# A change to a kernel

A Trainium2 kernel in raw Bass. Each change is traced through the code before it is run; then its result is given, and at the end why.

## The inputs

From the reference program:

~~~python
D_MODEL = 1024
BATCH = 1
SEQ = 256
DEPTH = 1
N_MIXERS = 4
CHUNK = 64
CONV_K = 5
PLE_DIM = 256
GDN_QK_HEADS = 8
GDN_V_HEADS = 16
GDN_HEAD_DIM = 128
GDN_KEY_WIDTH = GDN_QK_HEADS * GDN_HEAD_DIM
GDN_VAL_WIDTH = GDN_V_HEADS * GDN_HEAD_DIM
GDN_CONV_CH = 2 * GDN_KEY_WIDTH + GDN_VAL_WIDTH
GDN_IN = GDN_CONV_CH + GDN_VAL_WIDTH + 4 * GDN_V_HEADS
M2_D_INNER = 2 * D_MODEL
M2_HEAD_DIM = 64
M2_HEADS = M2_D_INNER // M2_HEAD_DIM
M2_GROUPS = 4
M2_HEADS_PER_GROUP = M2_HEADS // M2_GROUPS
M2_STATE = 128
M2_CONV_CH = M2_D_INNER + 2 * M2_GROUPS * M2_STATE
M2_IN = M2_D_INNER + M2_CONV_CH + 2 * M2_HEADS
HG_EXPAND = 128
HG_HEADS = D_MODEL // HG_EXPAND
HG_WIDTH = HG_HEADS * HG_EXPAND
HG_IN = 5 * HG_WIDTH
GLA_HEADS = 4
GLA_KEY_WIDTH = D_MODEL // 2
GLA_VAL_WIDTH = D_MODEL
GLA_K = GLA_KEY_WIDTH // GLA_HEADS
GLA_V = GLA_VAL_WIDTH // GLA_HEADS
GLA_GATE_RANK = 16
GLA_GATE_TEMP = 16.0
GLA_IN = 2 * GLA_KEY_WIDTH + 2 * GLA_VAL_WIDTH + 2 * GLA_GATE_RANK
def setup_inputs(seed=0):
    out = dict(first_inputs(seed))
    for name, value in second_inputs(seed + 1).items():
        if name != "x":
            out[name + "_2"] = value
    return out
def setup_inputs(seed=0):
    import zlib
    import numpy as np
    out = dict(_drawn_inputs(seed))
    spreads = {}
    factors = {'gdn_norm_w': 2.805,
     'moe_b_group': 8.0,
     'moe_b_router': 4.663,
     'e_norm_2': 2.729,
     'e_g_head_2': 4.725,
     'e_s_pool_2': 5.519,
     'o_norm_2': 3.845,
     'o_g_kv_2': 8.0,
     'o_g_q_2': 8.0,
     'o_g_k_2': 8.0}
    for name, (base, spread) in spreads.items():
        noise = np.random.default_rng([zlib.crc32(name.encode()), seed]).standard_normal(out[name].shape)
        drawn = base * np.exp(spread * noise) if base else spread * noise
        out[name] = jnp.asarray(drawn.astype(out[name].dtype))
    for name, factor in factors.items():
        out[name] = (out[name] * factor).astype(out[name].dtype)
    return out
~~~

## The kernel

This version passes the check below. Parts that the changes do not touch are left out, as marked.

~~~python
import numpy as np
import concourse.bass as bass
from concourse import mybir
F32 = mybir.dt.float32
ALU = mybir.AluOpType
ACT = mybir.ActivationFunctionType
AX, AXY = mybir.AxisListType.X, mybir.AxisListType.XY
P = 128
T = 256
NT = T // P
D = 1024
KT = D // P
UC = 256
QKH, VH, HD = 8, 16, 128
REP = VH // QKH
TAPS = 5
EXPERTS, TOPK, HID, GROUPS = 32, 2, 256, 4
EPG = EXPERTS // GROUPS
AH, AD = 4, 256
POOL_WINDOWS = (2, 4, 8, 16)
CH, CD = 16, 64
IH, IDIM = 4, 64
CAP = 32
GRP = 4
STEPS = EXPERTS // GRP
OUT_SLOTS = ((3, 0, 1, 2), (3, 0, 1, 2))
OUT_BANKS = (0, 1, 3, 4)
# ... lines 28 to 30 left out
ALPHA = 2.0 ** 0.25
BIG = 1e30
LEVELS = (1, 2, 4, 8, 16)
NSLOT = 18
TAKEN = -2.0 ** 126
ARENA = 27500
# ... lines 37 to 52 left out
        self.sem, self.base, self.step, self.n = sem, base, step, 0
    def up(self):
        self.n += self.step
        return self.sem, self.step
# ... lines 57 to 59 left out
    def last(self):
        assert self.base + self.n > 0
        return self.sem, self.base + self.n
class Signals:
    def __init__(self, nc):
        self.nc, self.idle, self.lent = nc, {}, []
    def of(self, engine, name, step=1):
        spare = self.idle.setdefault((engine, step), [])
        sem, base = spare.pop(0) if spare else (self.nc.alloc_semaphore(name), 0)
# ... lines 69 to 81 left out
    half = P // 2
# ... lines 83 to 108 left out
        "places": np.tile(np.arange(1, CAP + 1), (P, 1)),
# ... lines 110 to 122 left out
    at, out = 0, {}
# ... lines 124 to 127 left out
class Build:
    def __init__(self, nc, ins, out):
        self.nc, self.ins, self.out = nc, ins, out
        self.signals = Signals(nc)
        self.multiplied = [Signal(nc.alloc_semaphore(f"slot{s}_multiplied"), 0, 1) for s in range(NSLOT)]
        self.arrived = [Signal(nc.alloc_semaphore(f"slot{s}_arrived"), 0, 16) for s in range(NSLOT)]
        self.stored = Signal(nc.alloc_semaphore("output_stored"), 0, 16)
        self.ps = nc.alloc_psum_tensor("ps", [P, 8, 512], F32)
        self.slots = nc.alloc_sbuf_tensor("slots", [P, 6, KT, UC], F32)
        self.warm = nc.alloc_sbuf_tensor("warm", [P, 8], F32)
        self.spill = nc.alloc_sbuf_tensor("spill", [P, 1], mybir.dt.int32)
# ... lines 139 to 141 left out
        self.xt = nc.alloc_sbuf_tensor("xt", [P, KT, T], F32)
# ... lines 143 to 163 left out
    def bank(self, b, n=512, at=0):
        return self.ps[:, b, at:at + n]
    def four(self, b):
        return self.bank(b).rearrange("p (n j) -> p n j", n=4)
    def two(self, b, n=512):
        return self.bank(b, n).rearrange("p (n t) -> p n t", n=2)
    def col(self, k):
        return self.c["columns"][:, k:k + 1]
    def slot(self, s):
        if s < 6:
            return self.slots[:, s]
        if s < NSLOT - 2:
            at = ARENA - (NSLOT - 2 - s) * KT * UC
# ... lines 177 to 182 left out
        SP, filled = self.nc.sync, self.arrived[slot].n // 16
# ... lines 184 to 186 left out
    def project(self, lhs, units, halves, emptied=None, slots=(0, 1, 2, 3), base=0):
        M, groups, done = self.nc.tensor, 4 // halves, []
        for i in range(units // halves):
            cg = i % groups
# ... lines 191 to 204 left out
        M = self.nc.tensor
# ... lines 206 to 214 left out
    def turn_scalar(self, dst, ktiles, banks, turned, kept, scale=None):
        A, n = self.nc.scalar, len(banks)
# ... lines 217 to 225 left out
    def gdn(self):
        al, g, new = self.alloc, Place(), self.signals.of
# ... lines 228 to 261 left out
        g.dm, g.at = (al(n, M8) for n in ("dm", "at"))
# ... lines 263 to 268 left out
        g.step = ((0, 0), (1, 0), (1, 1), (0, 1))
        g.wab_in, g.gate_in, g.common, g.constants, self.x_in = (
            new("SP", n, 16) for n in ("wab_in", "gate_inputs_in", "common_in", "delta_constants_in", "x_in"))
# ... lines 272 to 303 left out
        SP, I = self.nc.sync, self.ins
# ... lines 305 to 358 left out
    def gdn_tensor(self, g):
        M, c, bank, ps = self.nc.tensor, self.c, self.bank, self.ps
        ident, hx, hq = c["ident"], g.halves, g.quarters
# ... lines 362 to 364 left out
        folded = lambda k, cc: self.xt[:, k, tile(cc)]
# ... lines 366 to 514 left out
        for half in range(2):
# ... lines 516 to 539 left out
        M.transpose(self.ps[0:64, 7, 0:P], g.cum[:, :, :, :].rearrange("p c w h -> p (c w h)"), ident).then_inc(
            *g.cum_turned.up())
        for part in range(2):
            project_half(1, 0, part)
        unit_sums(0)
        keys(0)
        for part in range(2):
# ... lines 547 to 553 stand in the diff
                level_y(h, 1)
            if step:
# ... lines 556 to 649 left out
        for cg in range(3):
            self.out_rest(0, cg, 0, 6)
        turn_out(QKH - 1)
        self.out_rest(0, 3, 0, 6)
        M.wait_ge(*self.y_made(2 * QKH))
# ... lines 655 to 670 stand in the diff
        M, s = self.nc.tensor, OUT_SLOTS[1][cg]
        if t == 0 and first == 0:
            M.wait_ge(*self.arrived[s](self.multiplied[s].n + 1))
        for k in range(first, end):
            q = M.matmul(self.out_bank(t, cg), self.yt[:, KT + k, t * P:(t + 1) * P], self.slots[:, s, k, :],
                         start=False, stop=(k == KT - 1), skip_group_check=True)
        if end == KT and t == 0:
            q.then_inc(*self.out_done.up())
        elif end == KT:
            q.then_inc(*self.multiplied[s].up())
    def gdn_scalar(self, g):
        A, bank, two, col, ps, hx = self.nc.scalar, self.bank, self.two, self.col, self.ps, g.halves
# ... lines 683 to 723 left out
        def cross(h):
# ... lines 725 to 727 left out
            for x in range(2):
                for a in range(2):
                    p, w = g.quarters[2 * x + a], a ^ x
                    src = bank(4, 256).rearrange("p (c z i) -> p c z i", c=2, z=4)[p, :, 2 * w:2 * w + 2]
                    q = A.activation(g.W[h % 3][p, :, 2 * w:2 * w + 2, 32 * (1 - a):32 * (2 - a)], src, ACT.Copy,
                                     scale=-1.0)
# ... lines 734 to 738 left out
        def scale_keys(h, n):
# ... lines 740 to 744 left out
            for v in range(REP):
                q = A.activation(g.kk[h % 2][:, n, v, :], g.ktm[:, cc, :], ACT.Copy,
                                 scale=g.rates[:, h, cc, 2 + w, v:v + 1])
            q.then_inc(*g.kk_made.up())
        def decay_state(h, n):
            cc, w = g.step[n]
            A.wait_ge(*g.s_kept(3 * h + n))
            for x in range(2):
                for v in range(REP):
                    q = A.activation(g.Sd[:, w ^ x, v, :], g.S[:, w ^ x, v, :], ACT.Copy,
                                     scale=g.eg[:, x, cc, w ^ x, 2 * h + v:2 * h + v + 1])
            q.then_inc(*g.s_decayed.up())
        def silu(h):
# ... lines 758 to 801 left out
        def keep_v(h):
            A.wait_ge(*g.v_turned(h + 1))
            A.wait_ge(*g.norms(h + 1))
            for cc in range(2):
                q = A.activation(g.vtm[h % 2][:, cc].rearrange("p v e -> p (v e)"), bank(2, 256, cc * 256), ACT.Copy,
                                 scale=g.invk[:, h, cc:cc + 1])
# ... lines 808 to 927 left out
    def gdn_vector(self, g):
        V, bank, ps, hx, c = self.nc.vector, self.bank, self.ps, g.halves, self.c
# ... lines 930 to 933 left out
        wide = lambda n: self.c[n].unsqueeze(1).to_broadcast([P, 2, 256])
# ... lines 935 to 1168 left out
    def moe(self):
        al, g, new = self.alloc, Place(), self.signals.of
        self.top = 0
# ... lines 1172 to 1178 stand in the diff
        g.e1, g.e2, g.o1, g.o2 = (al(n, [P, NT, EPG]) for n in ("e1", "e2", "o1", "o2"))
        g.place, g.rest = al("place", [P, NT, EXPERTS]), al("rest", [P, NT, EXPERTS])
        g.sb, g.sw = (al(n, [P, NT, GRP, CAP]) for n in ("sb", "sw"))
        g.xg = al("xg", [P, KT, P])
        g.sg, g.hm = (al(n, [P, HID]) for n in ("sg", "hm"))
        g.ht, g.swt = al("ht", [P, FT, P]), al("swt", [P, NT, P])
        g.og, g.cr = al("og", [P, D]), al("cr", [P, NT, 1])
        g.pt, g.lnf = al("pt", [P, 2, T]), al("lnf", [P, 2, 2, KT])
        assert self.top <= ARENA - (NSLOT - 8) * KT * UC
        spilled = g.xg[:, :, :].rearrange("p k s -> p (k s)").rearrange("p (z t n) -> p z t n", z=2, t=NT)
        g.sd, g.hd = spilled[:, 0], spilled[:, 1]
        g.hdt = g.og[:, 0:FT * T].rearrange("p (f t) -> p f t", f=FT)
# ... lines 1191 to 1216 stand in the diff
        self.moe_vector(g)
        self.nc.gpsimd.wait_ge(*g.spilled(2))
        self.nc.scalar.wait_ge(*g.spilled(2))
        self.nc.tensor.wait_ge(*g.spilled(2))
        self.nc.sync.wait_ge(*g.spilled(2))
# ... lines 1222 to 1230 left out
        self.moe_end_scalar(g)
        self.moe_end_vector(g)
        self.normed, self.p_embedded = g.normed, g.embedded
    def moe_sync(self, g):
        SP, I = self.nc.sync, self.ins
        SP.wait_ge(*self.y_made(2 * QKH))
        SP.dma_start(g.wr[:, :, :], I["w_route"]).then_inc(*g.loaded.up())
        SP.dma_start(g.br[:, :], I["b_route"].to_broadcast([P, GROUPS + EXPERTS])).then_inc(*g.loaded.up())
        SP.dma_start(g.lnf, I["lnf"]).then_inc(*g.loaded.up())
        SP.dma_start(g.pt[:, :, :], I["pt"]).then_inc(*g.loaded.up())
        for at, name in ((0, "ln_g"), (1, "ln_b")):
            SP.dma_start(g.rows[:, at], I[name][0, 0:1].to_broadcast([P, D])).then_inc(*g.loaded.up())
        self.fill(RING[11], U_MOE + 11)
# ... lines 1244 to 1284 stand in the diff
                                 g.sb[:, t].rearrange("p e s -> p (e s)"), start=(t == 0), stop=(t == NT - 1),
                                 skip_group_check=True)
                if k % 4 == 3:
                    q.then_inc(*(g.gathered_a if k == 3 else g.gathered).up())
        def scatter(i):
            M.wait_ge(*g.og_a(i + 1))
            M.wait_ge(*g.og_v(i + 1))
# ... lines 1292 to 1295 left out
            q.then_inc(*g.scattered.up())
        def arrived(i, j):
            slots = [RING[(12 * i + 4 * j + e) % NSLOT] for e in range(GRP)]
            for s in slots:
                M.wait_ge(*self.arrived[s](self.multiplied[s].n + 1))
# ... lines 1301 to 1306 stand in the diff
                if half == 0:
                    M.wait_ge(*g.xg_a(i + 1))
                    M.wait_ge(*g.xg_v(i + 1))
# ... lines 1310 to 1340 left out
            for b in range(2):
# ... lines 1342 to 1349 left out
                if b == 0:
                    q.then_inc(*g.downed.up())
            g.down.append(self.multiplied[slots[GRP - 1]].last())
        scatter(STEPS - 1)
# ... lines 1354 to 1368 stand in the diff
                A.wait_ge(*g.hm_made(i))
            A.activation(g.sg[:, :], self.bank(2, HID), ACT.Silu).then_inc(*g.silu.up())
            A.wait_ge(*g.sw_turned(i + 1))
            A.activation(g.swt[:, :, :], self.bank(3, T).rearrange("p (t s) -> p t s", t=NT), ACT.Copy).then_inc(
                *g.swt_kept.up())
            if i + 1 < STEPS:
                A.wait_ge(*g.gathered_a(i + 2))
                A.activation(g.xg[:, 0:4], g.half(0), ACT.Copy).then_inc(*g.xg_a.up())
            A.wait_ge(*g.h_turned(i + 1))
            A.activation(g.ht[:, :, :], self.bank(3, 2 * P, 2 * P).rearrange("p (f s) -> p f s", f=2),
                         ACT.Copy).then_inc(*g.ht_kept.up())
            A.wait_ge(*g.downed(i + 1))
            if i > 0:
                A.wait_ge(*g.scattered(i))
# ... lines 1383 to 1396 stand in the diff
        A.wait_ge(*g.var_ln(n))
        A.activation(var, var, ACT.Exp, scale=-0.5).then_inc(*g.var_exp.up())
# ... lines 1399 to 1405 stand in the diff
        q.then_inc(*g.xt_kept.up())
# ... lines 1407 to 1413 stand in the diff
        q.then_inc(*g.xt_kept_v.up())
    def norm_stats(self, g, t):
        V, st = self.nc.vector, g.stats
        for n in range(2):
# ... lines 1418 to 1432 stand in the diff
    def moe_vector(self, g):
        V, c, bank, m = self.nc.vector, self.c, self.bank, g.m
        NG = GROUPS + EXPERTS
        def v(q):
            q.then_inc(*g.step.up())
            V.wait_ge(*g.step.last())
        def first_of(o, x, mx, rank, n):
            v(V.tensor_tensor(o, x, mx.to_broadcast([P, NT, n]), ALU.is_equal))
            v(V.tensor_tensor(o, o, rank, ALU.mult))
# ... lines 1442 to 1519 stand in the diff
                V.wait_ge(*g.sw_turned(i))
            V.tensor_tensor(g.sw[:, :, :, :], g.sb[:, :, :, :], wide(g.combv[:, :, GRP * i:GRP * (i + 1)]),
# ... lines 1522 to 1527 stand in the diff
                V.wait_ge(*g.h_turned(i))
            V.tensor_tensor(g.hm[:, :], g.sg[:, :], bank(2, HID, HID), ALU.mult).then_inc(*g.hm_made.up())
            if i + 1 < STEPS:
                V.wait_ge(*g.gathered(i + 2))
                V.tensor_copy(g.xg[:, 4:8], g.half(1)).then_inc(*g.xg_v.up())
# ... lines 1533 to 1536 left out
    def spill_sync(self, g):
        SP = self.nc.sync
        SP.wait_ge(*g.scattered(STEPS))
        for i in range(EXPERTS):
            if i > 0:
                SP.wait_ge(*g.spill_downed(i))
            for z in range(3):
                unit = U_MOE + 12 * (i // GRP) + 4 * z + i % GRP
# ... lines 1545 to 1550 stand in the diff
                M.wait_ge(*g.spill_made(i))
            for t in range(NT):
# ... lines 1553 to 1563 left out
            for b in range(4):
                for f in range(FT):
                    q = M.matmul(bank(4 + b), g.hdt[:, f, (b // 2) * P:(b // 2 + 1) * P],
                                 g.wb[2][:, f * D + (b % 2) * 512:f * D + (b % 2 + 1) * 512], start=False,
                                 stop=True, skip_group_check=True)
# ... lines 1569 to 1574 stand in the diff
                A.wait_ge(*g.spill_made(i))
            for t in range(NT):
# ... lines 1577 to 1579 left out
            A.activation(g.hdt[:, :, :], self.bank(2).rearrange("p (f t) -> p f t", f=FT), ACT.Copy).then_inc(
                *g.spill_kept.up())
    def spill_vector(self, g):
        V = self.nc.vector
        for i in range(EXPERTS):
            if i > 0:
                V.wait_ge(*g.spill_made(i))
            V.tensor_copy(g.cr[:, :, :], g.rest[:, :, i:i + 1]).then_inc(*g.spill_share.up())
            V.wait_ge(*g.spill_share(i + 1))
            V.wait_ge(*g.spill_silu(i + 1))
            for t in range(NT):
                q = V.scalar_tensor_tensor(g.hd[:, t], self.bank(t, HID, HID), g.cr[:, t], g.sd[:, t],
                                           ALU.mult, ALU.mult)
            q.then_inc(*g.spill_made.up())
    def moe_end_tensor(self, g):
        M, wp = self.nc.tensor, self.flat(4).rearrange("p (f n) -> p f n", f=2)
        M.wait_ge(*g.loaded(6))
        M.wait_ge(*self.arrived[4](self.multiplied[4].n + 1))
        for cg in range(4):
            for t in range(NT):
                for f in range(2):
                    q = M.matmul(self.bank(cg, UC, t * UC), g.pt[:, f, t * P:(t + 1) * P],
                                 wp[:, f, cg * UC:(cg + 1) * UC], start=(f == 0), stop=(f == 1),
                                 skip_group_check=True)
            if cg == 1:
                for t in range(NT):
                    self.norm_tensor(g, 1, t, (4 + 2 * t, 5 + 2 * t))
# ... lines 1607 to 1614 stand in the diff
            self.norm_scalar(g, 1, t)
        for t in range(NT):
            self.norm_kept_scalar(g, 1, t, 4 + 2 * t)
    def moe_end_vector(self, g):
        V = self.nc.vector
        V.wait_ge(*g.scattered(STEPS))
        V.wait_ge(g.spill_over.sem, 1)
        def add(t):
# ... lines 1623 to 1636 left out
    def embed(self):
        al, g, new = self.alloc, Place(), self.signals.of
# ... lines 1639 to 1642 left out
        SP, A, V = self.nc.sync, self.nc.scalar, self.nc.vector
# ... lines 1644 to 1648 left out
        SP = self.nc.sync
# ... lines 1650 to 1652 left out
        g.projected = self.project(self.xt, 4, 1, base=4)
    def embed_scalar(self, g):
        A = self.nc.scalar
        for cg in range(4):
# ... lines 1657 to 1660 left out
        V = self.nc.vector
        for cg in range(4):
# ... lines 1663 to 1671 left out
    def even(self):
        al, g, new = self.alloc, Place(), self.signals.of
# ... lines 1674 to 1678 left out
        g.feat, g.st = al("feat", [P, FEATS]), al("st", [P, 4])
# ... lines 1680 to 1692 left out
        g.loaded = new("SP", "even_inputs_in", 16)
# ... lines 1694 to 1712 left out
        SP, I = self.nc.sync, self.ins
# ... lines 1714 to 1731 left out
    def norm_rows_scalar(self, g, src, sq, width, eps):
        A, st = self.nc.scalar, g.st
# ... lines 1734 to 1741 left out
        M, c, bank = self.nc.tensor, self.c, self.bank
# ... lines 1743 to 1770 left out
        g.projected = self.project(self.xt, 4, 1)
# ... lines 1772 to 1833 left out
        M, done = self.nc.tensor, []
# ... lines 1835 to 1846 left out
        A, bank = self.nc.scalar, self.bank
# ... lines 1848 to 1867 left out
        for cg in range(4):
# ... lines 1869 to 1915 left out
        V, c, bank = self.nc.vector, self.c, self.bank
        def v(q):
            q.then_inc(*g.step.up())
            V.wait_ge(*g.step.last())
# ... lines 1920 to 2000 left out
    def odd(self):
        al, g, new = self.alloc, Place(), self.signals.of
# ... lines 2003 to 2005 left out
        g.wki, g.feat, g.rb, g.st = al("wki", [P, KT, 132]), al("feat", [P, FEATS]), al("rb", [BUCKETS, CH]), al("st", [P, 4])
# ... lines 2007 to 2022 left out
        g.loaded, g.bias_out, g.bias_in = (
            new("SP", n, 16) for n in ("odd_inputs_in", "bias_rows_stored", "bias_tiles_in"))
# ... lines 2025 to 2055 left out
        SP, I = self.nc.sync, self.ins
# ... lines 2057 to 2072 left out
    def odd_tensor(self, g):
        M, c, bank = self.nc.tensor, self.c, self.bank
# ... lines 2075 to 2104 left out
        for t in range(NT):
            S = (t + 1) * P
# ... lines 2107 to 2149 left out
        def logits(n):
            t, i = n // 4, n % 4
            S = (t + 1) * P
            if n == 0:
                M.wait_ge(*g.q_kept(4))
                M.wait_ge(*g.k_kept(4))
            else:
                M.wait_ge(*g.biased(n))
            for j in range(4):
                h = 4 * i + j
                r = slice(CD * (h % 2), CD * (h % 2) + CD)
                q = M.matmul(bank(h % 2, S, (j // 2) * S), g.qT[r, h // 2, t * P:(t + 1) * P],
                             g.kT[r, h // 2, 0:S], start=True, stop=True, skip_group_check=True)
            q.then_inc(*g.logits.up())
# ... lines 2164 to 2257 left out
    def odd_scalar(self, g):
        A, bank = self.nc.scalar, self.bank
# ... lines 2260 to 2273 left out
        for t in range(NT):
            S = (t + 1) * P
# ... lines 2276 to 2346 left out
        A.activation(qn, qn, ACT.Exp, scale=-0.5).then_inc(*g.q_exp.up())
# ... lines 2348 to 2360 left out
    def odd_vector(self, g):
        V, c, bank = self.nc.vector, self.c, self.bank
        def v(q):
            q.then_inc(*g.step.up())
            V.wait_ge(*g.step.last())
# ... lines 2366 to 2370 left out
        for t in range(NT):
            S = (t + 1) * P
# ... lines 2373 to 2470 left out
    def odd_gpsimd(self, g):
        G = self.nc.gpsimd
        G.wait_ge(*g.bias_in(2))
        for t in range(NT):
            S = (t + 1) * P
# ... lines 2476 to 2484 left out
    A = {}
# ... lines 2486 to 2496 left out
    wide = lambda w: w.reshape(2, P, D).transpose(1, 0, 2).reshape(P, KT, UC)
# ... lines 2498 to 2502 left out
    g0, e1 = 5 * D, 5 * D + 2 * AH
# ... lines 2504 to 2517 left out
    A["w_route"] = ktile(np.concatenate([I["moe_w_group"][0], I["moe_w_router"][0]], 1))
# ... lines 2519 to 2539 left out
    I = {k: np.asarray(v) for k, v in inputs.items()}
    A = layout(I)
    for k in KEEP:
        A[k] = I[k]
# ... lines 2544 to 2553 left out
    A = arrays_of(inputs)
# ... lines 2555 to 2559 left out
~~~

## The check

Each version is built for the chip and then run in the instruction-level simulator with its race detector on. The run must end, and the outputs must be finite and agree with the reference within bounds. A version can fail by a data race, a semaphore race, a deadlock, NaN or inf, wrong values, a read of memory that it has not written, or a refusal by the build. The simulator fills memory that was never written with NaN and refuses most reads of bytes that still belong to an earlier tile. The race detector takes semaphore waits and drains, with what follows from them, as order. Queue order serves between TensorE's matmuls and transposes, except in the row-tile case below; on another engine it does not order a compute instruction's write after an earlier compute instruction's read, whatever the distance. It also counts as data races, when nothing orders them, two engines on one PSUM bank and 32-partition quadrant, reads included; two matmuls from different row tiles of one tiling mode into one bank and quadrant; and two Pool instructions in which different Q7 cores both read or both write the same 16 partitions, the cores being counted from each operand's start partition. A wait on an engine's compute instruction covers its earlier compute instructions. Most reads of SBUF or PSUM bytes last written under another tensor's name are refused, padding included.

## Change 1, to the kernel above

~~~diff
--- before.py
+++ after.py
@@ -547,7 +547,8 @@
             project_half(1, 1, part)
         for part in range(2):
             project_half(0, 2, part)
-        self.out_free = [g.z_kept(2 * QKH - 1), g.z_kept(2 * QKH), g.y_kept(5 * QKH), g.w_crossed(QKH)]
+        self.out_free = [g.z_kept(2 * QKH - 1), g.z_kept(2 * QKH), g.y_kept(5 * QKH), g.w_crossed(QKH),
+                         g.s_kept(3 * QKH)]
         for h in range(QKH + 1):
             level, step, ahead, last = h < QKH, h > 0, h + 1 < QKH, h == QKH
             if level:
@@ -655,16 +656,18 @@
         for cg in range(4):
             self.out_rest(0, cg, 6, KT)
     def out_bank(self, t, cg):
-        return self.bank(OUT_BANKS[2 * t + cg // 2], UC, cg % 2 * UC)
+        return self.bank(5, UC) if (t, cg) == (1, 3) else self.bank(OUT_BANKS[2 * t + cg // 2], UC, cg % 2 * UC)
     def out_part(self, cg, part):
         M, s, t = self.nc.tensor, OUT_SLOTS[0][cg], part // 2
         if part == 0:
             M.wait_ge(*self.arrived[s](self.multiplied[s].n + 1))
         if part % 2 == 0 and cg % 2 == 0:
             M.wait_ge(*self.out_free[2 * t + cg // 2])
+        if (cg, part) == (3, 2):
+            M.wait_ge(*self.out_free[4])
         for k in range(4 * (part % 2), 4 * (part % 2) + 4):
             q = M.matmul(self.out_bank(t, cg), self.yt[:, k, t * P:(t + 1) * P], self.slots[:, s, k, :],
-                         start=(cg % 2 == 0 and k == 0), stop=False, skip_group_check=True)
+                         start=((cg % 2 == 0 or (t, cg) == (1, 3)) and k == 0), stop=False, skip_group_check=True)
         if part == 3:
             q.then_inc(*self.multiplied[s].up())
     def out_rest(self, t, cg, first, end):
@@ -1172,7 +1175,7 @@
         NG, FT = GROUPS + EXPERTS, HID // P
         g.rows = al("rows", [P, 2, D])
         g.wr, g.br = al("w_route", [P, KT, NG]), al("b_route", [P, NG])
-        g.stats = al("stats", [P, NT, 14])
+        g.stats, g.nm = al("stats", [P, NT, 26]), al("nm", [P, NT])
         g.lg = al("lg", [P, NT, NG])
         g.comb, g.sel = (al(n, [P, NT, GROUPS, EPG]) for n in ("comb", "sel"))
         g.m, g.g1 = al("m", [P, NT, 8]), al("g1", [P, NT, GROUPS])
@@ -1191,26 +1194,32 @@
         g.wb = [self.flat(s) for s in (6, 7, 8)]
         g.selv = g.sel[:, :, :, :].rearrange("p t g e -> p t (g e)")
         g.combv = g.comb[:, :, :, :].rearrange("p t g e -> p t (g e)")
+        g.wgb = g.xg[:, :, 0:2 * NG].rearrange("p k (z n) -> p k z n", z=2)
+        g.shift = g.hm[:, 0:NT * NG].rearrange("p (t n) -> p t n", t=NT)
+        g.raw_units = ((0, 0, 4, 6, 1), (0, 4, 4, 7, 2), (1, 0, 4, 6, 3), (1, 4, 2, 7, 4), (1, 6, 2, 3, 5))
         g.half = lambda b: self.bank(b).rearrange("p (k s) -> p k s", k=KT // 2)
         g.loaded = new("SP", "moe_inputs_in", 16)
-        (g.turned, g.routed, g.counted, g.spill_max, g.gathered_a, g.gathered, g.sw_turned, g.h_turned, g.downed,
-         g.scattered) = (
-            new("PE", n) for n in ("x_turned_in_banks", "routed", "counted", "spill_max", "gathered_low",
+        (g.turned, g.raw_turned, g.folded, g.routed, g.counted, g.spill_max, g.gathered_a, g.gathered, g.sw_turned,
+         g.h_turned, g.downed, g.scattered) = (
+            new("PE", n) for n in ("x_turned_in_banks", "raw_x_turned", "route_sums", "routed", "counted", "spill_max",
+                                   "gathered_low",
                                    "gathered", "weights_turned", "hidden_turned", "down_product", "scattered"))
-        (g.var_ln, g.var_exp, g.group_exp, g.top_exp, g.xt_kept, g.xg_a, g.silu, g.swt_kept, g.ht_kept, g.og_a) = (
-            new("ACT", n) for n in ("var_ln", "var_exp", "group_exp", "top_exp", "xt_kept", "low_rows_kept",
+        (g.var_ln, g.var_exp, g.group_exp, g.top_exp, g.raw_kept, g.scaled, g.xt_kept, g.xg_a, g.silu, g.swt_kept,
+         g.ht_kept, g.og_a) = (
+            new("ACT", n) for n in ("var_ln", "var_exp", "group_exp", "top_exp", "raw_x_kept", "rows_scaled", "xt_kept",
+                                    "low_rows_kept",
                                     "gate_silu", "weights_kept", "hidden_kept", "low_out_kept"))
-        (g.x_added, g.var, g.normed, g.step, g.shifted, g.top_gap, g.selected, g.spilled, g.sw_made,
+        (g.x_added, g.stats_made, g.wgb_made, g.nm_made, g.var, g.normed, g.step, g.shifted, g.top_gap, g.selected, g.spilled, g.sw_made,
          g.sb_made, g.xg_v, g.hm_made, g.og_v, g.centred, g.xt_kept_v) = (
-            new("DVE", n) for n in ("x_added", "variance", "x_normed", "vector_step", "logits_shifted", "top_gap",
+            new("DVE", n) for n in ("x_added", "stats_made", "route_weights_folded", "mean_scaled", "variance", "x_normed", "vector_step", "logits_shifted", "top_gap",
                                     "selected", "any_spilled", "weights_placed", "rows_placed", "high_rows_kept",
                                     "hidden_made", "high_out_kept", "rows_centred", "high_xt_kept"))
         g.spill_in, g.spill_hidden, g.spill_turned, g.spill_downed, g.spill_over, g.spill_silu, g.spill_kept, \
-            g.spill_made, g.spill_share = (
+            g.spill_made, g.spill_share, g.spill_x_turned, g.spill_x_kept = (
                 Signal(self.nc.alloc_semaphore(n), 0, step) for n, step in (
                     ("spilled_weights_in", 16), ("spilled_products", 1), ("spilled_turned", 1),
                     ("spilled_downed", 1), ("spilled_over", 1), ("spilled_silu", 1), ("spilled_kept", 1),
-                    ("spilled_made", 1), ("spilled_share", 1)))
+                    ("spilled_made", 1), ("spilled_share", 1), ("spilled_x_turned", 1), ("spilled_x_kept", 1)))
         self.moe_sync(g)
         self.moe_tensor(g)
         self.moe_scalar(g)
@@ -1244,41 +1253,65 @@
         for u in (17, 14, 15, 16):
             self.fill(RING[u], U_MOE + u)
         self.fill(RING[13], U_MOE + 13)
-        SP.wait_ge(*g.normed(2))
-        for at, name in ((0, "ln_g"), (1, "ln_b")):
-            SP.dma_start(g.rows[:, at], I[name][0, 1:2].to_broadcast([P, D])).then_inc(*g.loaded.up())
         for u in range(NSLOT, 3 * EXPERTS):
+            if u == 3 * NSLOT:
+                SP.wait_ge(*g.normed(2))
+                for at, name in ((0, "ln_g"), (1, "ln_b")):
+                    SP.dma_start(g.rows[:, at], I[name][0, 1:2].to_broadcast([P, D])).then_inc(*g.loaded.up())
             self.fill(RING[u % NSLOT], U_MOE + u)
         for s in (4, 0, 1, 2, 3, 5):
             self.fill(s, U_PE + s)
     def moe_tensor(self, g):
         M, bank, c = self.nc.tensor, self.bank, self.c
         FT, NG = HID // P, GROUPS + EXPERTS
-        for cg in range(3):
-            self.out_rest(1, cg, 0, KT)
-        self.norm_tensor(g, 0, 0, OUT_BANKS[0:2])
+        def turn_raw(u):
+            t, k0, n, b, added = g.raw_units[u]
+            M.wait_ge(*g.x_added(added))
+            if u > 1:
+                M.wait_ge(*g.raw_kept(u - 1))
+            for k in range(n):
+                q = M.transpose(bank(b, P, k * P), self.x[:, t, (k0 + k) * P:(k0 + k + 1) * P], c["ident"])
+            q.then_inc(*g.raw_turned.up())
+        def route(u):
+            t, k0, n, b, added = g.raw_units[u]
+            M.wait_ge(*g.raw_kept(u + 1))
+            for k in range(k0, k0 + n):
+                q = M.matmul(bank(2 * t, NG), self.xt[:, k, t * P:(t + 1) * P], g.wgb[:, k, 0], start=(k == 0),
+                             stop=(k == KT - 1), skip_group_check=True)
+            if k0 + n == KT:
+                q.then_inc(*g.routed.up())
+        self.out_rest(1, 0, 0, KT)
+        turn_raw(0)
+        turn_raw(1)
+        self.out_rest(1, 1, 0, KT)
+        M.wait_ge(*g.wgb_made(2))
+        for k in range(KT):
+            q = M.matmul(bank(1, 2 * NG), c["ones"], g.wgb[:, k].rearrange("p z n -> p (z n)"), start=(k == 0),
+                         stop=(k == KT - 1), skip_group_check=True)
+        q.then_inc(*g.folded.up())
+        self.out_rest(1, 2, 0, KT)
+        turn_raw(2)
+        route(0)
+        route(1)
         self.out_rest(1, 3, 0, KT)
+        turn_raw(3)
+        route(2)
+        turn_raw(4)
+        route(3)
+        route(4)
         self.projected = [self.out_done(2), self.out_done(4)] + [
-            self.multiplied[OUT_SLOTS[1][cg]].last() for cg in (1, 3)]
-        M.wait_ge(*g.loaded(6))
-        for t in range(NT):
-            M.wait_ge(*g.xt_kept(t + 1))
-            M.wait_ge(*g.xt_kept_v(t + 1))
-            for k in range(KT):
-                q = M.matmul(bank(2, NG, t * NG), self.xt[:, k, t * P:(t + 1) * P], g.wr[:, k, :],
-                             start=(k == 0), stop=(k == KT - 1), skip_group_check=True)
-            if t == 0:
-                self.norm_tensor(g, 0, 1, OUT_BANKS[2:4])
-        q.then_inc(*g.routed.up())
+            self.multiplied[OUT_SLOTS[1][cg]].last() for cg in (1, 2, 3)]
         M.wait_ge(*g.selected(1))
         M.matmul(bank(3, EXPERTS), c["upto_all"], g.selv[:, 0], start=True, stop=True, skip_group_check=True)
         M.matmul(bank(3, EXPERTS, EXPERTS), c["ones"], g.selv[:, 0], start=True, stop=False, skip_group_check=True)
         M.matmul(bank(3, EXPERTS, EXPERTS), c["upto_all"], g.selv[:, 1], start=False, stop=True,
                  skip_group_check=True).then_inc(*g.counted.up())
-        M.wait_ge(*g.spilled(1))
-        M.matmul(bank(1, 1), c["ones"], g.m[:, 0, 0:1], start=True, stop=True).then_inc(*g.spill_max.up())
         def gather(i):
             M.wait_ge(*g.sb_made(i + 1))
+            if i == 0:
+                M.wait_ge(*g.scaled(2))
+            if i == 1:
+                M.wait_ge(*g.normed(2))
             for k in range(KT):
                 for t in range(NT):
                     q = M.matmul(bank(k // 4, P, k % 4 * P), self.x[:, t, k * P:(k + 1) * P],
@@ -1301,6 +1334,9 @@
             return slots
         g.hidden, g.down = [], []
         gather(0)
+        M.wait_ge(*g.spilled(1))
+        M.matmul(bank(3, 1, 4 * P - 1), c["ones"], g.m[:, 0, 0:1], start=True, stop=True,
+                 skip_group_check=True).then_inc(*g.spill_max.up())
         for i in range(STEPS):
             for half in range(2):
                 slots = arrived(i, half)
@@ -1354,15 +1390,33 @@
     def moe_scalar(self, g):
         A = self.nc.scalar
         A.preload_act_table_set("natural_log_exp_and_others")
-        for t in range(NT):
-            self.norm_scalar(g, 0, t)
-            self.norm_kept_scalar(g, 0, t, OUT_BANKS[2 * t])
+        def keep_raw(u):
+            t, k0, n, b, added = g.raw_units[u]
+            A.wait_ge(*g.raw_turned(u + 1))
+            A.activation(self.xt[:, k0:k0 + n, t * P:(t + 1) * P], self.four(b)[:, 0:n], ACT.Copy).then_inc(
+                *g.raw_kept.up())
+        def scale_rows(t):
+            A.wait_ge(*g.nm_made(t + 1))
+            A.wait_ge(*g.raw_turned(2 + 3 * t))
+            A.activation(self.x[:, t], self.x[:, t], ACT.Identity, scale=g.stats[:, t, 25:26],
+                         bias=g.nm[:, t:t + 1]).then_inc(*g.scaled.up())
+        keep_raw(0)
+        self.norm_scalar(g, 0, 0)
+        keep_raw(1)
+        scale_rows(0)
+        for u in (2, 3, 4):
+            keep_raw(u)
+        self.norm_scalar(g, 0, 1)
+        scale_rows(1)
         A.wait_ge(*g.shifted(1))
         A.activation(g.e1[:, :, 0:GROUPS], g.e1[:, :, 0:GROUPS], ACT.Exp).then_inc(*g.group_exp.up())
         A.wait_ge(*g.top_gap(1))
         A.activation(g.m[:, :, 4], g.m[:, :, 4], ACT.Exp).then_inc(*g.top_exp.up())
         A.wait_ge(*g.gathered_a(1))
-        A.activation(g.xg[:, 0:4], g.half(0), ACT.Copy).then_inc(*g.xg_a.up())
+        for k in range(4):
+            q = A.activation(g.xg[:, k], self.bank(0, P, k * P), ACT.Identity, scale=g.lnf[:, 0, 0, k:k + 1],
+                             bias=g.lnf[:, 0, 1, k:k + 1])
+        q.then_inc(*g.xg_a.up())
         for i in range(STEPS):
             A.wait_ge(*g.hidden[i])
             if i > 0:
@@ -1383,14 +1437,14 @@
             A.activation(g.og[:, 0:512], self.bank(0), ACT.Copy).then_inc(*g.og_a.up())
     def norm_tensor(self, g, row, t, banks):
         M = self.nc.tensor
-        M.wait_ge(*g.centred(2 * row + t + 1))
+        M.wait_ge(*g.centred(t + 1))
         for j in range(2):
             for k in range(4):
                 q = M.transpose(self.bank(banks[j], P, k * P), self.x[:, t, (4 * j + k) * P:(4 * j + k + 1) * P],
                                 self.c["ident"])
             q.then_inc(*g.turned.up())
     def norm_scalar(self, g, row, t):
-        A, var = self.nc.scalar, g.stats[:, t, 13:14]
+        A, var = self.nc.scalar, g.stats[:, t, 25:26]
         n = 2 * row + t + 1
         A.wait_ge(*g.var(n))
         A.activation(var, var, ACT.Ln, bias=self.col(1)).then_inc(*g.var_ln.up())
@@ -1399,7 +1453,7 @@
     def norm_kept_scalar(self, g, row, t, bank):
         A = self.nc.scalar
         A.wait_ge(*g.loaded(6))
-        A.wait_ge(*g.turned(2 * (2 * row + t) + 1))
+        A.wait_ge(*g.turned(2 * t + 1))
         for k in range(4):
             q = A.activation(self.xt[:, k, t * P:(t + 1) * P], self.bank(bank, P, k * P), ACT.Identity,
                              scale=g.lnf[:, row, 0, k:k + 1], bias=g.lnf[:, row, 1, k:k + 1])
@@ -1407,7 +1461,7 @@
     def norm_kept_vector(self, g, row, t, bank):
         V = self.nc.vector
         V.wait_ge(*g.loaded(6))
-        V.wait_ge(*g.turned(2 * (2 * row + t) + 2))
+        V.wait_ge(*g.turned(2 * t + 2))
         for k in range(4, KT):
             q = V.tensor_scalar(self.xt[:, k, t * P:(t + 1) * P], self.bank(bank, P, (k - 4) * P),
                                 g.lnf[:, row, 0, k:k + 1], g.lnf[:, row, 1, k:k + 1], ALU.mult, ALU.add)
@@ -1418,15 +1472,15 @@
             q = V.bn_stats(st[:, t, 6 * n:6 * n + 6], self.x[:, t, n * 512:(n + 1) * 512])
         q.then_inc(*g.step.up())
         V.wait_ge(*g.step.last())
-        V.bn_aggr(st[:, t, 12:14], st[:, t, 0:12]).then_inc(*g.var.up())
+        V.bn_aggr(st[:, t, 24:26], st[:, t, 0:12]).then_inc(*g.var.up())
     def norm_centre(self, g, row, t):
         V, st, x = self.nc.vector, g.stats, self.x[:, t]
         V.wait_ge(*g.var_exp(2 * row + t + 1))
-        V.tensor_scalar(x, x, st[:, t, 12:13], st[:, t, 13:14], ALU.subtract, ALU.mult).then_inc(*g.centred.up())
+        V.tensor_scalar(x, x, st[:, t, 24:25], st[:, t, 25:26], ALU.subtract, ALU.mult).then_inc(*g.centred.up())
     def norm_rows(self, g, row, t):
         V, x = self.nc.vector, self.x[:, t]
         V.wait_ge(*g.loaded(6 + 2 * row))
-        V.wait_ge(*g.turned(2 * (2 * row + t) + 2))
+        V.wait_ge(*(g.gathered(1) if row == 0 else g.turned(2 * t + 2)))
         V.tensor_tensor(x, x, g.rows[:, 0], ALU.mult).then_inc(*g.step.up())
         V.wait_ge(*g.step.last())
         V.tensor_tensor(x, x, g.rows[:, 1], ALU.add).then_inc(*g.normed.up())
@@ -1442,78 +1496,100 @@
             v(V.tensor_reduce(m[:, :, 7], o, AX, ALU.max))
             v(V.tensor_tensor(o, o, m[:, :, 7].unsqueeze(2).to_broadcast([P, NT, n]), ALU.is_equal))
         V.wait_ge(*self.x_in(1))
-        for t in range(NT):
-            for j in range(2):
-                V.wait_ge(*self.projected[2 * t + j])
-                x = self.x[:, t, j * 512:(j + 1) * 512]
-                V.scalar_tensor_tensor(x, x, ALPHA, bank(OUT_BANKS[2 * t + j]), ALU.mult, ALU.add).then_inc(
-                    *g.x_added.up())
-            V.wait_ge(*g.x_added.last())
-            self.norm_stats(g, t)
-            self.norm_centre(g, 0, t)
-            self.norm_kept_vector(g, 0, t, OUT_BANKS[2 * t + 1])
-            self.norm_rows(g, 0, t)
+        base = bank(1, 2 * NG).rearrange("p (z n) -> p z n", z=2)
+        def add_out(n, t, at, width, b):
+            V.wait_ge(*self.projected[n])
+            x = self.x[:, t, at:at + width]
+            V.scalar_tensor_tensor(x, x, ALPHA, bank(b, width), ALU.mult, ALU.add).then_inc(*g.x_added.up())
+            V.wait_ge(*g.x_added(n + 1))
+            for m in range(at // UC, (at + width) // UC):
+                q = V.bn_stats(g.stats[:, t, 6 * m:6 * m + 6], self.x[:, t, m * UC:(m + 1) * UC])
+            q.then_inc(*g.stats_made.up())
+        def variance(t):
+            V.wait_ge(*g.stats_made(2 + 3 * t))
+            V.bn_aggr(g.stats[:, t, 24:26], g.stats[:, t, 0:24]).then_inc(*g.var.up())
+        def logits(t):
+            V.wait_ge(*g.var_exp(t + 1))
+            V.scalar_tensor_tensor(g.nm[:, t:t + 1], g.stats[:, t, 24:25], -1.0, g.stats[:, t, 25:26], ALU.mult,
+                                   ALU.mult).then_inc(*g.nm_made.up())
+            V.wait_ge(*g.nm_made(t + 1))
+            V.wait_ge(*g.folded(1))
+            v(V.scalar_tensor_tensor(g.shift[:, t], base[:, 0], g.nm[:, t:t + 1], g.br[:, :], ALU.mult, ALU.add))
+            V.wait_ge(*g.routed(t + 1))
+            v(V.scalar_tensor_tensor(g.lg[:, t], bank(2 * t, NG), g.stats[:, t, 25:26], g.shift[:, t], ALU.mult,
+                                     ALU.add))
+        add_out(0, 0, 0, 512, 0)
+        add_out(1, 0, 512, 512, 1)
+        variance(0)
+        V.wait_ge(*g.loaded(3))
+        for z in range(2):
+            V.tensor_tensor(g.wgb[:, :, z], g.wr[:, :, :], g.lnf[:, 0, z].unsqueeze(2).to_broadcast([P, KT, NG]),
+                            ALU.mult).then_inc(*g.wgb_made.up())
+        add_out(2, 1, 0, 512, 3)
+        V.wait_ge(*g.folded(1))
+        v(V.tensor_tensor(g.br[:, :], g.br[:, :], base[:, 1], ALU.add))
+        add_out(3, 1, 512, UC, 4)
+        logits(0)
+        add_out(4, 1, 768, UC, 5)
+        variance(1)
+        logits(1)
         r4 = c["rank4"].rearrange("p (t n) -> p t n", t=NT)
         r8 = c["rank8"].rearrange("p (t n) -> p t n", t=NT)
         lg, g1, e1, e2, o1, o2 = g.lg, g.g1, g.e1, g.e2, g.o1, g.o2
         comb, sel = g.comb, g.sel
         gl = lg[:, :, 0:GROUPS]
-        V.wait_ge(*g.routed(1))
-        v(V.tensor_tensor(lg[:, :, :], bank(2, NT * NG).rearrange("p (t n) -> p t n", t=NT),
-                          g.br[:, :].unsqueeze(1).to_broadcast([P, NT, NG]), ALU.add))
         v(V.tensor_reduce(m[:, :, 0], gl, AX, ALU.max))
         V.tensor_tensor(e1[:, :, 0:GROUPS], gl, m[:, :, 0].unsqueeze(2).to_broadcast([P, NT, GROUPS]),
                         ALU.subtract).then_inc(*g.shifted.up())
         first_of(g1[:, :, :], gl, m[:, :, 0].unsqueeze(2), r4, GROUPS)
+        byg = lambda x: (x.unsqueeze(2).to_broadcast([P, NT, GROUPS, EPG]),
+                         g1[:, :, :].unsqueeze(3).to_broadcast([P, NT, GROUPS, EPG]))
+        el = lg[:, :, GROUPS:].rearrange("p t (g e) -> p t g e", g=GROUPS)
+        v(V.tensor_tensor(comb[:, :, :, :], el, byg(e2)[1], ALU.mult))
+        v(V.tensor_reduce(e2[:, :, :], comb[:, :, :, :].rearrange("p t g e -> p t e g"), AX, ALU.add))
+        v(V.tensor_reduce(m[:, :, 2], e2[:, :, :], AX, ALU.max))
+        first_of(o1[:, :, :], e2[:, :, :], m[:, :, 2].unsqueeze(2), r8, EPG)
+        v(V.scalar_tensor_tensor(e2[:, :, :], o1[:, :, :], -BIG, e2[:, :, :], ALU.mult, ALU.add))
+        v(V.tensor_reduce(m[:, :, 3], e2[:, :, :], AX, ALU.max))
+        first_of(o2[:, :, :], e2[:, :, :], m[:, :, 3].unsqueeze(2), r8, EPG)
+        v(V.tensor_tensor(e2[:, :, :], o1[:, :, :], o2[:, :, :], ALU.add))
+        V.tensor_tensor(sel[:, :, :, :], *byg(e2), ALU.mult).then_inc(*g.selected.up())
+        V.tensor_tensor(m[:, :, 4], m[:, :, 3], m[:, :, 2], ALU.subtract).then_inc(*g.top_gap.up())
+        place, rest = g.place, g.rest
+        wide = lambda w: w.unsqueeze(3).to_broadcast([P, NT, GRP, CAP])
+        places = c["places"].unsqueeze(1).unsqueeze(1).to_broadcast([P, NT, GRP, CAP])
+        def rows_placed(i):
+            V.tensor_tensor(g.sb[:, :, :, :], places, wide(place[:, :, GRP * i:GRP * (i + 1)]), ALU.is_equal).then_inc(
+                *g.sb_made.up())
+        V.wait_ge(*g.counted(1))
+        v(V.tensor_tensor(place[:, :, :], bank(3, NT * EXPERTS).rearrange("p (t n) -> p t n", t=NT),
+                          g.selv, ALU.mult))
+        rows_placed(0)
+        v(V.tensor_scalar(rest[:, :, :], place[:, :, :], CAP + 0.5, None, ALU.is_ge))
+        V.tensor_reduce(m[:, 0, 0:1], rest[:, :, :], AXY, ALU.max).then_inc(*g.spilled.up())
         V.wait_ge(*g.group_exp(1))
         v(V.tensor_reduce(m[:, :, 1], e1[:, :, 0:GROUPS], AX, ALU.add))
         v(V.reciprocal(m[:, :, 1], m[:, :, 1]))
-        el = lg[:, :, GROUPS:].rearrange("p t (g e) -> p t g e", g=GROUPS)
-        for t in range(NT):
-            v(V.tensor_tensor(comb[:, t], el[:, t], g1[:, t, :].unsqueeze(2).to_broadcast([P, GROUPS, EPG]), ALU.mult))
-        for a, b in ((0, 1), (2, 3), (0, 2)):
-            v(V.tensor_tensor(comb[:, :, a], comb[:, :, a], comb[:, :, b], ALU.add))
-        v(V.tensor_copy(e1[:, :, :], comb[:, :, 0]))
-        v(V.tensor_reduce(m[:, :, 2], e1[:, :, :], AX, ALU.max))
-        first_of(o1[:, :, :], e1[:, :, :], m[:, :, 2].unsqueeze(2), r8, EPG)
-        v(V.scalar_tensor_tensor(e2[:, :, :], o1[:, :, :], -BIG, e1[:, :, :], ALU.mult, ALU.add))
-        v(V.tensor_reduce(m[:, :, 3], e2[:, :, :], AX, ALU.max))
-        first_of(o2[:, :, :], e2[:, :, :], m[:, :, 3].unsqueeze(2), r8, EPG)
-        V.tensor_tensor(m[:, :, 4], m[:, :, 3], m[:, :, 2], ALU.subtract).then_inc(*g.top_gap.up())
         V.wait_ge(*g.top_exp(1))
         v(V.tensor_scalar(m[:, :, 5], m[:, :, 4], 1.0, None, ALU.add))
         v(V.reciprocal(m[:, :, 5], m[:, :, 5]))
         v(V.tensor_tensor(m[:, :, 5], m[:, :, 5], m[:, :, 1], ALU.mult))
         v(V.tensor_tensor(m[:, :, 6], m[:, :, 5], m[:, :, 4], ALU.mult))
-        v(V.tensor_tensor(e2[:, :, :], o1[:, :, :], o2[:, :, :], ALU.add))
-        byg = lambda x, t: (x[:, t].unsqueeze(1).to_broadcast([P, GROUPS, EPG]),
-                            g1[:, t, :].unsqueeze(2).to_broadcast([P, GROUPS, EPG]))
-        for t in range(NT):
-            q = V.tensor_tensor(sel[:, t], *byg(e2, t), ALU.mult)
-        q.then_inc(*g.selected.up())
         v(V.tensor_tensor(o1[:, :, :], o1[:, :, :], m[:, :, 5].unsqueeze(2).to_broadcast([P, NT, EPG]), ALU.mult))
         v(V.tensor_tensor(o2[:, :, :], o2[:, :, :], m[:, :, 6].unsqueeze(2).to_broadcast([P, NT, EPG]), ALU.mult))
         v(V.tensor_tensor(o1[:, :, :], o1[:, :, :], o2[:, :, :], ALU.add))
+        v(V.tensor_tensor(comb[:, :, :, :], *byg(o1), ALU.mult))
+        V.wait_ge(*g.gathered(1))
+        for k in range(4, KT):
+            q = V.tensor_scalar(g.xg[:, k], self.bank(1, P, (k - 4) * P), g.lnf[:, 0, 0, k:k + 1],
+                                g.lnf[:, 0, 1, k:k + 1], ALU.mult, ALU.add)
+        q.then_inc(*g.xg_v.up())
         for t in range(NT):
-            v(V.tensor_tensor(comb[:, t], *byg(o1, t), ALU.mult))
-        place, rest = g.place, g.rest
-        V.wait_ge(*g.counted(1))
-        v(V.tensor_tensor(place[:, :, :], bank(3, NT * EXPERTS).rearrange("p (t n) -> p t n", t=NT),
-                          g.selv, ALU.mult))
-        v(V.tensor_scalar(rest[:, :, :], place[:, :, :], CAP + 0.5, None, ALU.is_ge))
-        V.tensor_reduce(m[:, 0, 0:1], rest[:, :, :], AXY, ALU.max).then_inc(*g.spilled.up())
+            self.norm_rows(g, 0, t)
         V.wait_ge(*g.spilled(1))
         v(V.tensor_tensor(rest[:, :, :], rest[:, :, :], g.combv, ALU.mult))
         V.wait_ge(*g.spill_max(1))
-        V.tensor_copy(self.spill[:, 0:1], bank(1, 1)).then_inc(*g.spilled.up())
-        wide = lambda w: w.unsqueeze(3).to_broadcast([P, NT, GRP, CAP])
-        places = c["places"].unsqueeze(1).unsqueeze(1).to_broadcast([P, NT, GRP, CAP])
-        def rows_placed(i):
-            V.tensor_tensor(g.sb[:, :, :, :], places, wide(place[:, :, GRP * i:GRP * (i + 1)]), ALU.is_equal).then_inc(
-                *g.sb_made.up())
-        rows_placed(0)
-        V.wait_ge(*g.gathered(1))
-        V.tensor_copy(g.xg[:, 4:8], g.half(1)).then_inc(*g.xg_v.up())
+        V.tensor_copy(self.spill[:, 0:1], bank(3, 1, 4 * P - 1)).then_inc(*g.spilled.up())
         for i in range(STEPS):
             V.wait_ge(*g.sb_made(i + 1))
             if i > 0:
@@ -1522,6 +1598,8 @@
                             ALU.mult).then_inc(*g.sw_made.up())
             if i + 1 < STEPS:
                 V.wait_ge(*g.sw_made(i + 1))
+                if i == 0:
+                    V.wait_ge(*g.gathered(1))
                 rows_placed(i + 1)
             V.wait_ge(*g.silu(i + 1))
             if i > 0:
@@ -1545,6 +1623,15 @@
                 SP.dma_start(g.wb[z], self.ins["wu"][unit].rearrange("p a b -> p (a b)")).then_inc(*g.spill_in.up())
     def spill_tensor(self, g):
         M, FT, bank = self.nc.tensor, HID // P, self.bank
+        M.wait_ge(*g.og_a(STEPS))
+        M.wait_ge(*g.og_v(STEPS))
+        for j in range(KT // 2):
+            for k in range(2):
+                for t in range(NT):
+                    q = M.transpose(bank(j, P, (2 * k + t) * P), self.x[:, t, (2 * j + k) * P:(2 * j + k + 1) * P],
+                                    self.c["ident"])
+            q.then_inc(*g.spill_x_turned.up())
+        M.wait_ge(*g.spill_x_kept(KT // 2))
         for i in range(EXPERTS):
             M.wait_ge(*g.spill_in(3 * i + 3))
             if i > 0:
@@ -1569,6 +1656,9 @@
             q.then_inc(*(g.spill_over if i == EXPERTS - 1 else g.spill_downed).up())
     def spill_scalar(self, g):
         A, FT = self.nc.scalar, HID // P
+        for j in range(KT // 2):
+            A.wait_ge(*g.spill_x_turned(j + 1))
+            A.activation(self.xt[:, 2 * j:2 * j + 2, :], self.two(j), ACT.Copy).then_inc(*g.spill_x_kept.up())
         for i in range(EXPERTS):
             A.wait_ge(*g.spill_hidden(i + 1))
             if i > 0:
@@ -1607,8 +1697,8 @@
         q.then_inc(*self.multiplied[4].up())
         g.embedded = self.multiplied[4].last()
         for t in range(NT):
-            M.wait_ge(*g.xt_kept(NT + t + 1))
-            M.wait_ge(*g.xt_kept_v(NT + t + 1))
+            M.wait_ge(*g.xt_kept(t + 1))
+            M.wait_ge(*g.xt_kept_v(t + 1))
     def moe_end_scalar(self, g):
         self.nc.scalar.preload_act_table_set("natural_log_exp_and_others")
         for t in range(NT):
~~~

### Trace

1. Hunks in order.
- `out_free` gains `g.s_kept(3 * QKH)`.
- `out_bank` sends (t, cg) = (1, 3) to bank 5, and `out_part` waits and starts there.
- `stats` grows to 26 columns and `nm` is new.
- `wgb` is a view of `xg`, `shift` a view of `hm`, and `raw_units` uses banks 6, 7, 3. New signals are added.
- `moe_sync` delays the second `ln_g`/`ln_b` loads to u = 54.
- `moe_tensor` routes from un-normalised x with folded weights, in banks 0, 1, 2. The spill maximum moves to bank 3, column 511.
- `moe_scalar` keeps raw x, scales rows and applies `lnf` to the first gather.
- Norm helpers use columns 24 and 25 and new counts for `turned` and `centred`.
- `moe_vector` is reordered, with a new `V.wait_ge(*g.loaded(3))`.
- The spill path rebuilds `xt`. `moe_end` counts drop by NT.

2. Space. `rows` 2048, `wr` 288, `br` 36, `stats` 52, `nm` 2, `lg` 72, `comb`+`sel` 128, `m` 16, `g1` 8, four small 64, `place`+`rest` 128, `sb`+`sw` 512, `xg` 1024, `sg`+`hm` 512, `ht`+`swt` 512, `og` 1024, `cr` 2, `pt` 512, `lnf` 32 come to 6972 words, or 27888 bytes. The assert allows 27500 - 10·2048 = 7020 words, or 28080 bytes. It fits without padding; the allocator body is left out.

3. Output banks. For cg 2, t 1 the chain starts in bank 4. For cg 3 it starts in bank 5 at k = 0, and `out_rest` continues with `start=False`. `add_out(3..4)` reads 256 columns each from banks 4 and 5. `projected` has five entries: `out_done(2)`, `out_done(4)`, and slots 0, 1, 2 for cg 1, 2, 3. These match `add_out(0..4)`. Bank 5's earlier users are left out; the added `s_kept(24)` wait is the printed guard.

4. Could the raw transposes overwrite a bank still read? Unit 0 uses bank 6 after `x_added(1)`, and unit 2 uses bank 6 after `raw_kept(1)`. Unit 3 uses bank 7 after `raw_kept(2)`. Unit 4 uses bank 3 after `x_added(5)`, later than `add_out(2)`'s read. The route chain for t = 0 takes bank 0 after `raw_kept(1)`, which follows `x_added(1)`. The fold takes bank 1 after `wgb_made(2)`, which on Vector follows `add_out(1)`. Each start clears a bank holding no other open group, so the whole-bank clearing of accumulate bits that the Trainium skill states (PSUM page) harms nothing.

5. Is there a cycle?
- PE turns units 0 and 1, then needs `wgb_made(2)`. Vector needs only `out_done(4)`, `stats_made(2)` and the loads.
- PE unit 2 needs `x_added(3)`, given by `out_rest(1, 1)` before it.
- `route(1)` needs `raw_kept(2)`. Scalar reaches it after `var(1)`, which Vector issues before `wgb`.
- `scale_rows(0)` needs `nm_made(1)`, issued in `logits(0)` after `add_out(3)`, whose product is `out_rest(1, 2)`.
- `turn_raw(4)` needs `x_added(5)`, after `routed(1)` and `out_rest(1, 3)`, both earlier on PE.
- `gather(0)` needs `sb_made(1)` and `scaled(2)`. Vector's wait for `gathered(1)` comes after `rows_placed(0)`.
- SP at u = 54 waits for `normed(2)`, which needs `loaded(6)` and `gathered(1)`, both independent of those later fills.
There is no cycle.

6. Arithmetic. `base[:, 0]` is the sum of g·W and `base[:, 1]` the sum of b·W on every partition. `nm` is -mean·rstd; `shift` is nm·base0 + br + base1; `lg` is raw·rstd + shift. This is the normalised routing. For the first gather x is only centred and scaled, and `lnf[:, 0, 0, k]`, `lnf[:, 0, 1, k]` finish it per feature. An empty place receives the bias, but its `sw` weight is zero.

7. In-place x. `scale_rows(t)` waits for `nm_made(t + 1)`, later on Vector than the `bn_stats` reads of that t, and `raw_turned(2)` or `raw_turned(5)` covers the PE reads. `norm_rows` waits for `gathered(1)`, and `gather(1)` for `normed(2)`. The `xg` bytes used as `wgb` are read by `route(4)` before `gather(0)` on PE, and both rewrites wait for gathers. Those orders hold.

8. Row 1 counts. `turned` is now raised only in row 1, so `turned(2 * t + 1)` is right. `centred(t + 1)` likewise. `var` still counts both rows, so n = 3 and 4 are right. `spill_max` in bank 3 runs after `spilled(1)`, past the read of the counts, and later writers of bank 3 wait for `sw_made(1)`, past the copy.

9. Who writes `wr`, `br` and `lnf` before `V.tensor_tensor(g.wgb[:, :, z], g.wr[:, :, :], ...)`? `moe_sync` issues `wr`, `br`, `lnf`, `pt`, `ln_g`, `ln_b`, each with `.then_inc(*g.loaded.up())`, one semaphore at 16 each. No wait stands between the six. The change waits for `g.loaded(3)`, base + 48.

10. Can 48 be met otherwise? The Trainium skill's DMA page says each engine's part posts its own +1, that completion is not FIFO per issuing engine, and that two transfers in flight on one semaphore can satisfy a threshold before the earlier one lands. With six in flight, `pt` and the two row loads can alone give 48, or pieces of all six can. The three wanted are not pinned down. The removed tensor wait was `g.loaded(6)`, the total of the batch, which is unambiguous; the surviving `loaded(6 + 2 * row)` waits are also totals, since loads 7 and 8 follow `normed(2)`.

11. Does something else order those loads before Vector's read? Preceding Vector waits are `x_in(1)`, `projected[0]`, `projected[1]`, `x_added`, `stats_made`. PE's printed waits in this region name `arrived`, `x_added`, `raw_kept`, none tied to these three transfers. The first `loaded(6)` on Vector is in `norm_rows`, much later. Issue order on SP does not serve. So the wait at 48 stands as the only guard, and different increments can meet it.

12. Weighing. Banks, counts, algebra and space hold on printed lines. The partial wait on a shared DMA semaphore is exposed on every schedule as an ambiguous wait, with a data race on `wr`, `br`, `lnf` as its consequence. The semaphore report is expected first. The remaining doubt is whether the detector accepts same-queue transfers as ordered. The forecast is a semaphore race at `V.wait_ge(*g.loaded(3))`.

Verdict before the run: it fails with a semaphore race (chance of passing: 17 in 100).

### Result

The version failed with a semaphore race.

~~~text
SemaphoreRace: DVE (I-7648) waits for semaphore $137 wab_in >= 64, which can be met by SP (I-6447) (incremented it to 32), SP (I-6448) (incremented it to 48), SP (I-6449) (incremented it to 64) and also by SP (I-6450) (incremented it to 80), SP (I-6451) (incremented it to 96), SP (I-6452) (incremented it to 112): on hardware the wait may pass after either.
~~~

## Trying a fix

Steps 9 to 11 found it: the wait for `g.loaded(3)` is the message's `wab_in >= 64`, base 16 plus 48; I-6447 to I-6452 are the six loads. A repair can wait for the batch total, `g.loaded(6)`, 112, which no proper subset of the six reaches.

~~~diff
--- before.py
+++ after.py
@@ -1522,5 +1522,5 @@
         add_out(1, 0, 512, 512, 1)
         variance(0)
-        V.wait_ge(*g.loaded(3))
+        V.wait_ge(*g.loaded(6))
         for z in range(2):
             V.tensor_tensor(g.wgb[:, :, z], g.wr[:, :, :], g.lnf[:, 0, z].unsqueeze(2).to_broadcast([P, KT, NG]),
~~~

The new wait needs all six increments, so `wr`, `br` and `lnf` have landed. Loads 7 and 8 follow `normed(2)`, later on Vector, so they cannot meet it. The six loads depend only on `y_made(2 * QKH)`, hence no cycle, and no count or space changes. PE and Scalar inherit the order through `wgb_made(2)` and `gathered_a(1)`. The remaining risk is a second fault hidden behind the first, such as one in bank 5, whose earlier users are left out. Chance of passing: 76 in 100.

The patched version passed the check.

The pass confirms that a wait for all six loads clears the report and that no second fault shows in this check; the patched version was not run on a chip. The patch cures the fault but adds more order than needed: the products that make `wgb` now also wait for `pt` and the two row loads, which they do not read. The printed waits for `g.loaded(6)` in the code for row 1 and in `moe_end_tensor` do not count loads 7 and 8. They are safe, because those loads follow `normed(2)`, which itself follows a wait for the first six.

## Why change 1 failed

The deciding rule is in the message ("can be met by ... and also by") and in the Trainium skill's DMA page: transfers in flight on one semaphore can fill a threshold early, and completion is not FIFO per issuing engine. Before the change, every printed wait on `g.loaded` was for six, the whole first batch, or for all eight, and loads 7 and 8 followed `normed(2)`. By that page a chip could also read stale weights; not run.

The trace in hindsight. The forecast before the run was right, and steps 9 to 11 decided it.

Step 11 is false in one detail: "PE's printed waits in this region name `arrived`, `x_added`, `raw_kept`" omits `M.wait_ge(*g.wgb_made(2))`. That wait follows the Vector read, so the conclusion stands.

The space sum of 6972 words against 7020 holds. Step 8's "wait for `sw_made(1)`" and step 5's treatment of fills rest partly on left-out lines, as does bank 5's earlier use in step 3.

The result settles step 12's doubt: issue on the same queue does not order the semaphore increments of the six transfers. The trace named no independent second fault, and the patched version showed none.

To carry over. When a change adds an earlier wait on a DMA semaphore shared by several transfers, check every increment that the wait does not count. Each must be ordered after the wait, or after the increments that the wait does count. Where one is ordered after neither, count it in the threshold too, or give the early transfers a semaphore of their own.
